# A change to a kernel

A Trainium2 kernel in raw Bass. Each change is traced through the code before it is run; then its result is given, and at the end why.

## The inputs

From the reference program:

~~~python
D_MODEL = 1024
BATCH = 1
SEQ = 256
DEPTH = 2
DEC_BATCH = 8
DEC_SEQ = 4
PAST_LEN = 2048
PAGE_SIZE = 128
N_MIXERS = 2
N_CONV_LAYERS = (DEPTH + N_MIXERS - 1) // N_MIXERS
N_RET_LAYERS = DEPTH // N_MIXERS
CONV_DIM = D_MODEL
CONV_WIDTH = 3
RET_HEADS = 4
RET_DK = D_MODEL // RET_HEADS
RET_DV = 2 * RET_DK
RET_CHUNK = 128
ROPE_BASE = 10000.0
N_MEM = 256
XA_HEADS = 4
XA_DIM = D_MODEL // XA_HEADS
XA_WIDTH = XA_HEADS * XA_DIM
N_GROUPS = 4
EXPERTS_PER_GROUP = 8
N_EXPERTS = N_GROUPS * EXPERTS_PER_GROUP
TOP_K_IN_GROUP = 2
EXPERT_FF = 256
EPS = 1e-6
CONV_MIX_W = 3 * CONV_DIM
CONV_IN = CONV_MIX_W + XA_WIDTH
CONV_OUT_IN = CONV_DIM + XA_WIDTH
RET_MIX_W = 2 * RET_HEADS * RET_DK + 2 * RET_HEADS * RET_DV
RET_IN = RET_MIX_W + XA_WIDTH
RET_OUT_IN = RET_HEADS * RET_DV + XA_WIDTH
kernel_name = 'hybrid_conv_retention_hmoe_step'
_drawn_inputs = setup_inputs
def setup_inputs(seed: int = 0) -> dict:
    key = jax.random.key(seed)
    ks = jax.random.split(key, 24)
    f32 = jnp.float32
    def nrm(k, shape, scale):
        return jax.random.normal(k, shape, f32) * scale
    return {
        'x_prompt': nrm(ks[0], (BATCH, SEQ, D_MODEL), 1.0),
        'x_sample': nrm(ks[1], (DEC_BATCH, DEC_SEQ, D_MODEL), 1.0),
        'state_conv': nrm(ks[2], (N_CONV_LAYERS, DEC_BATCH, CONV_WIDTH - 1, CONV_DIM), 1.0),
        'state_ret': nrm(ks[3], (N_RET_LAYERS, DEC_BATCH, RET_HEADS, RET_DK, RET_DV), 0.25),
        'cache_mem_k': nrm(ks[4], (DEPTH, DEC_BATCH, N_MEM, XA_HEADS, XA_DIM), 1.0),
        'cache_mem_v': nrm(ks[5], (DEPTH, DEC_BATCH, N_MEM, XA_HEADS, XA_DIM), 1.0),
        'mem_prompt': nrm(ks[6], (BATCH, N_MEM, D_MODEL), 1.0),
        'norm_mix': 1.0 + nrm(ks[7], (DEPTH, D_MODEL), 0.02),
        'norm_ffn': 1.0 + nrm(ks[8], (DEPTH, D_MODEL), 0.02),
        'mem_norm': 1.0 + nrm(ks[9], (DEPTH, D_MODEL), 0.02),
        'w_mem_kv': nrm(ks[10], (DEPTH, D_MODEL, 2 * XA_WIDTH), D_MODEL ** -0.5),
        'conv_w_in': nrm(ks[11], (N_CONV_LAYERS, D_MODEL, CONV_IN), D_MODEL ** -0.5),
        'conv_w': nrm(ks[12], (N_CONV_LAYERS, CONV_WIDTH, CONV_DIM), CONV_WIDTH ** -0.5),
        'conv_w_out': nrm(ks[13], (N_CONV_LAYERS, CONV_OUT_IN, D_MODEL), CONV_OUT_IN ** -0.5),
        'ret_w_in': nrm(ks[14], (N_RET_LAYERS, D_MODEL, RET_IN), D_MODEL ** -0.5),
        'ret_gn': 1.0 + nrm(ks[15], (N_RET_LAYERS, RET_HEADS * RET_DV), 0.02),
        'ret_w_out': nrm(ks[16], (N_RET_LAYERS, RET_OUT_IN, D_MODEL), RET_OUT_IN ** -0.5),
        'moe_w_group': nrm(ks[17], (DEPTH, D_MODEL, N_GROUPS), D_MODEL ** -0.5),
        'moe_w_router': nrm(ks[18], (DEPTH, D_MODEL, N_EXPERTS), D_MODEL ** -0.5),
        'moe_w_gate_up': nrm(ks[19], (DEPTH, N_EXPERTS, D_MODEL, 2 * EXPERT_FF), D_MODEL ** -0.5),
        'moe_w_down': nrm(ks[20], (DEPTH, N_EXPERTS, EXPERT_FF, D_MODEL), EXPERT_FF ** -0.5),
        'final_norm': 1.0 + nrm(ks[21], (D_MODEL,), 0.02),
    }
def setup_inputs(seed=0):
    import zlib
    import numpy as np
    out = dict(_drawn_inputs(seed))
    spreads = {}
    factors = {'mem_norm': 2.768, 'ret_gn': 3.099, 'final_norm': 2.752}
    for name, (base, spread) in spreads.items():
        noise = np.random.default_rng([zlib.crc32(name.encode()), seed]).standard_normal(out[name].shape)
        drawn = base * np.exp(spread * noise) if base else spread * noise
        out[name] = __import__('jax').numpy.asarray(drawn.astype(out[name].dtype))
    for name, factor in factors.items():
        out[name] = (out[name] * factor).astype(out[name].dtype)
    return out
~~~

## The kernel

This version passes the check below. Parts that the changes do not touch are left out, as marked.

~~~python
from contextlib import ExitStack
import numpy as np
import concourse.bass as bass
from concourse import mybir
F32 = mybir.dt.float32
I32 = mybir.dt.int32
U32 = mybir.dt.uint32
ALU = mybir.AluOpType
ACT = mybir.ActivationFunctionType
AX = mybir.AxisListType
P = 128
D = 1024
KD = D // P
TP, NB, NS = 256, 8, 4
TD = NB * NS
T = TP + TD
PAST = 2048
NM = 256
H = 4
DV = 512
FF = 256
NE, NG = 32, 4
EPG = NE // NG
EPS = 1e-6
SLOT = 4096
R = 7
SPILL = 6
FILL = 1
CAP = 32
PASSES = -(-T // CAP)
PK = 4
PACKS = NE // PK
SPILL_PE = {"picked": 1, "turned": 2, "gate_up": 3, "gates_turned": 4, "act_turned": 5, "rows": 6}
SPILL_DVE = {"began": 1, "selected": 2, "gated": 3, "x_out": 7, "xt_out": 9, "gates_out": 10, "silu": 11, "act": 12,
             "actT_out": 13, "rows_out": 15, "added": 23}
STEP_PE, STEP_DVE = 14, 22
FIRST = ((0, 2), (2, 4), (4, 8))
PIECE = (0, 0, 1, 1, 2, 2, 2, 2)
BIG = 3.0e38
BLK = [(0, 128), (128, 128), (256, 32)]
# ... lines 41 to 47 stand in the diff
        out += [("gu", (l, i, c)) for c in range(4)]
        if l == 0 and i in MEMORY_IN:
            out.append(("kv1", MEMORY_IN[i]))
        out += [("dn", (l, i, n)) for n in range(2)]
    return out
HOLD = 3
RIN_BLOCKS = (2, 3, 5, 6, 8, 9, 11, 12)
SEQ_B = ([("rin", 0)]
         + [x for h in range(H) for x in [("rin", 3 * h + c) for c in (1, 2, 3)] + [("st", 2 * h + f) for f in range(2)]]
         + [("rin", 13)]
         + [("kc1", c) for c in range(4)] + [("vc1", c) for c in range(4)] + [("rout", c) for c in range(6)])
SEQ = SEQ_A + pack_sequence(0) + SEQ_B + pack_sequence(1)
EXTRA = {("gu", (0, 1, 1)): 0, ("gu", (0, 1, 2)): 4, ("gu", (1, 1, 1)): 1, ("gu", (1, 1, 2)): 2, ("gu", (1, 1, 3)): 3,
         ("gu", (0, 0, 3)): 5, ("gu", (1, 0, 3)): 6,
         ("dn", (1, 2, 1)): 8, ("gu", (1, 3, 0)): 9, ("dn", (0, 2, 1)): 10,
         ("dn", (0, 2, 0)): 11}
# ... lines 64 to 70 stand in the diff
                                      (("gu", (1, 1, 3)), 0), (("gu", (1, 1, 3)), 1)),
                  ("dn", (1, 1, 0)): ((("gu", (1, 1, 2)), 0), (("gu", (1, 0, 3)), 1)),
                  ("dn", (1, 1, 1)): ((("gu", (1, 0, 3)), 2), (("gu", (1, 0, 3)), 3), (("gu", (1, 0, 3)), 4)),
                  ("gu", (1, 3, 1)): ((("dn", (1, 2, 1)), 0), (("gu", (1, 3, 0)), 0))}
BY_HALVES = {("gu", (0, 1, 3)): 0, ("dn", (1, 1, 0)): 1}
HELD_BEFORE = {("dn", (1, 2, 1)): ("gu", (1, 1, 1)), ("gu", (1, 3, 0)): ("gu", (1, 1, 2)),
               ("dn", (0, 2, 1)): ("gu", (0, 1, 1)), ("dn", (0, 2, 0)): ("gu", (0, 1, 2))}
SPLIT = ("gu", (1, 2, 0))
RING = [name for name in SEQ if name not in EXTRA]
for held in range(HOLD + 1):
    RING.insert(RING.index(("rin", 0)) + 1 + R * held, ("held", held))
AT = {name: n for n, name in enumerate(RING)}
LOADS = {name: sum(1 for m in range(n % R, n + 1, R) if RING[m][0] != "held") for n, name in enumerate(RING)}
SPILL_AT = {("dn", (l, PACKS - 1, 1)): l for l in range(2)}
def constant_columns():
    cols = [("ident", P), ("ones", P), ("tri", P), ("cos", T), ("sin", T),
            ("decay", H * 2 * P), ("dmask", TD), ("inner", H * NS), ("tail", 2 * H), ("kvm", 2 * H), ("fold", P),
            ("neghalf", 3), ("thr", PASSES - 1), ("slots", CAP)]
    at, out = 0, {}
    for n, w in cols:
        out[n] = (at, w)
        at += w
    return out, at
def parameter_columns():
    cols = [("mix0", 8), ("mix1", 8), ("ffn0", 8), ("ffn1", 8), ("mem0", 8), ("mem1", 8), ("final", 8),
            ("gn", 16), ("cw", 24), ("eps", 1)]
    at, out = 0, {}
    for n, w in cols:
        out[n] = (at, w)
        at += w
    return out, at
CC, NCC = constant_columns()
PC, NPC = parameter_columns()
def build(nc, a):
    with ExitStack() as ctx:
# ... lines 106 to 108 left out
        def S(name):
            if name not in sems:
                sems[name] = ctx.enter_context(nc.semaphore(name))
            return sems[name]
# ... lines 113 to 126 left out
        def ar(off, n):
            return arena[:, off:off + n]
        def v3(ap, k):
            return ap.rearrange("p (k t) -> p k t", k=k)
        def v4(ap, o, k):
            return ap.rearrange("p (o k n) -> p o k n", o=o, k=k)
        HM1, KTO, VO, SQO, CATO, PHO, QMO = 0, 2048, 4096, 6144, 8448, 15360, 18688
# ... lines 134 to 142 left out
        qx = v3(ar(PHO, 8 * T), 8)
# ... lines 144 to 151 left out
        kept = v3(ar(PHO + 2752, T), 2)
        u_sb = v3(ar(PHO + 2752 + T, T), 2)
# ... lines 154 to 156 left out
        second_w = [v3(ring[:, held + 8 * T + 1024:held + 8 * T + 1536], 4), v3(ar(SQO + 1760, 512), 4)]
        zr = v3(ar(PHO, 4 * T), 4)
        kept_r, u_r, rot2 = v3(ar(PHO + 4 * T, T), 2), v3(ar(PHO + 5 * T, T), 2), ar(PHO + 6 * T, T)
        full = [ar(SQO + 576 + 306 * i, 306) for i in range(2)]
        yc = [ar(SQO + 1188 + 288 * i, T) for i in range(2)]
        stc = v3(ar(PHO + 2304, 128), 8)
        cvp = v3(ar(PHO + 2432, 16), 8)
        cvs = v3(ar(PHO + 2448, 128), 8)
        Pm = [hT_[:, 256 * i:256 * i + 256] for i in range(2)]
        PT = [v3(hT_[:, 512 + 512 * i:1024 + 512 * i], 2) for i in range(2)]
        od = hT_[:, 1536:1792]
        mx, nb_, rs, rr = (small[:, 9 * i:9 * i + 9] for i in range(4))
        qTh, kTh = v3(ar(PHO, 576), 2), v3(ar(PHO + 576, 576), 2)
        vtok = v3(ar(PHO + 2304, 1024), 2)
        s1, on = v3(ar(HM1, 1024), 2), v3(ar(HM1 + 1024, 1024), 2)
        ktail, ST = v3(ar(SQO, 512), 2), ar(SQO + 512, 384)
        rot = ar(SQO + 896, 288)
        dec = CATO + 16 * T
        early = v3(ar(CATO + 2048, KD * T), KD)
        cosr, sinr = ar(SQO + 1184, T), ar(SQO + 1472, T)
        vdec, odec, ocr = ar(dec, 512), ar(dec + 512, 512), ar(dec + 1024, 512)
        kvar = [ar(dec + 1536 + 256 * i, 256) for i in range(2)]
        STd = ar(dec + 2048, TD)
        th = [ar(SQO + 1184 + 288 * i, T) for i in range(2)]
        bn6, mv, gv = small[:, 36:48], small[:, 48:52], small[:, 52:56]
        idle = small[0:1, 62:63]
        nrm = ar(PHO + 2752, 576)
        ms, rstd = nrm[:, 0:288], nrm[:, 288:576]
        ro = [PHO]
        def rt(n, dt=F32):
            x = ar(ro[0], n)
            ro[0] += n
# ... lines 189 to 202 stand in the diff
        cmx, cgt, npf = rt(1), rt(PASSES - 1), rt(1)
        rk = v3(rt(3 * NE), 3)
        router = rt(576)
        wr_sb, lpart = router[:, 0:288], router[:, 288:576]
        ms3, rstd3 = rt(3), rt(3)
        npass = small[:, 60:62].bitcast(I32)
        ROUTE = 1728
        assert ro[0] <= PHO + ROUTE and PHO + ROUTE + 3072 <= 20992
        XGO = CATO + 2048 + SLOT
        htok_ = v3(ar(PHO + ROUTE, 2048), 2)
        htok = [htok_[:, b, :] for b in range(2)]
        htok3 = ar(PHO + ROUTE + 2048, 256)
        yo_, xg_ = [ar(CATO + o, 1024) for o in (2048, 4096)], [ar(CATO + o, 1024) for o in (3072, 5120)]
        onehot = ar(SQO, 3 * P).rearrange("p (b c s) -> p b c s", b=3, c=PK)
        gated = ar(SQO + 384, 3 * P).rearrange("p (b c s) -> p b c s", b=3, c=PK)
        onehot_m, gated_m = v3(ar(SQO, 3 * P), 3), v3(ar(SQO + 384, 3 * P), 3)
        act_, tg = ar(SQO + 768, FF), ar(SQO + 1024, FF)
        actT = v3(ar(SQO + 1280, FF), 2)
        GT = ar(SQO + (KD - 1) * T, T)
        xgT = v3(ar(XGO, 1024), KD)
        xgT_x, xg_x = v3(ar(HM1, 1024), KD), ar(HM1 + 1024, 1024)
        def slot(s):
            return ring[:, s * SLOT:(s + 1) * SLOT]
        def landed(eng, name):
            n = AT[name]
            eng.wait_ge(S(f"landed{n % R}"), 16 * LOADS[name])
            return slot(n % R)
        def beside(name):
            half, waves = SLOT // 2, CC["cos"][0]
            return {0: (ar(CATO, half), ar(CATO + 4608, 1536), ar(CATO + 4096, 512)),
                    1: (ar(KTO, half), ar(VO, half)),
# ... lines 234 to 236 left out
                    5: (ar(PHO + ROUTE + 2304, 1536), ar(KTO + 1024, 1024), ar(SQO + 768, 1536)),
# ... lines 238 to 243 left out
        def first_half():
            waves = CC["cos"][0]
            return ar(PHO + ROUTE + 2304, 1536), cst[:, waves + 1088:waves + 1600]
# ... lines 247 to 272 left out
        def wait_used(eng, name):
            k, c = name
            if k in ("gu", "dn"):
                l, i, part = c
                eng.wait_ge(S("gu_sum" if k == "gu" else "y_sum"), (4 if k == "gu" else 2) * (PACKS * l + i) + part + 1)
                return
            sem, v = {"kv0": ("kv_sum", 2 * (c + 1)), "kv1": ("kv_sum", 8 + 2 * (c + 1)),
# ... lines 280 to 299 left out
            return c % 2 == 0 and c + 2 < OUT_CHUNKS[i]
        def out_order(i):
            order = [("t3", 0), ("t1", 0), ("t2", 0), ("t4", 0)]
            for c in range(OUT_CHUNKS[i] - 1):
                for what in OUT_STEPS:
                    order.append((what, c))
                    if what in BESIDE and turns_next(i, c):
                        order.append((BESIDE[what], c // 2 + 1))
            return order + [("tile", o) for o in range(4, KD)]
        OUT_ORDER = [{key: n + 1 for n, key in enumerate(out_order(i))} for i in range(2)]
        RIN_FIRST = CIN_MIXED + len(OUT_ORDER[0])
        OUT_FIRST = (CIN_MIXED, RIN_FIRST + 4 + 5 * len(RIN_BLOCKS))
        def out_mixed(i, what, c):
            return OUT_FIRST[i] + OUT_ORDER[i][(what, c)]
        def tile_done(i, o):
            if o >= 4:
                return out_mixed(i, "tile", o)
            return out_mixed(i, "x21" if o < 2 else "x12", OUT_CHUNKS[i] - 2)
        def projected(i, c, p):
            return (0, 7 * 3 + 4, 7 * 3 + 4 + 7 * 5 + 4)[i] + 7 * c + p
        OUT_PRODUCT = {"p7": 1, "p1": 2, "p2": 3, "p6": 4, "p5": 5, "p4": 6, "p3": 7}
        def out_summed(i, what, c):
            return (0, 3 * 3 + 5 * len(RIN_BLOCKS))[i] + 3 * c + {"s3": 1, "s1": 2, "s4": 3}[what]
        def out_kept(i, c):
            return (CIN_KEPT, CIN_KEPT + 3 + 3 * len(RIN_BLOCKS))[i] + c + 1
        def out_quarter(i, c, q):
            return v4(slot(AT[(("cout", "rout")[i], c)] % R)[:, q * quarter:(q + 1) * quarter], 2, 4)
        def out_turned(i, b):
            at = ((CATO + 16 * T, KTO), (SQO, PHO + ROUTE, CATO))[i][b]
            return [v3(ar(at + 2 * T * n, 2 * T), 4) for n in range(4)]
        def out_banks():
            return [v3(bank[b][:, 0:T], 2) for b in (3, 2, 1, 4)]
# ... lines 332 to 338 stand in the diff
            return RIN_FIRST + 4 + 5 * RIN_BLOCKS.index(c) + ("c11", "u3", "c22", "c21", "c12").index(what) + 1
        def rin_kept(what, c):
            return CIN_KEPT + 3 + 3 * RIN_BLOCKS.index(c) + ("p1", "u2", "p5").index(what) + 1
        def rin_summed(what, c):
            return 3 * 3 + 5 * RIN_BLOCKS.index(c) + {"s3": 1, "s2": 3, "s1": 4, "s4": 5}[what]
        def rin_quarter(c, q):
            w = slot(AT[("rin", c)] % R)[:, q * quarter:(q + 1) * quarter]
            return [v3(w[:, 512 * o:512 * o + 512], 4) for o in range(2)]
        def rin_whole(c, q):
            return slot(AT[("rin", c)] % R)[:, q * quarter:(q + 1) * quarter]
        def quad_banks(h):
            return bank[4:8] if h == H - 1 else bank[0:4]
        def block_banks(c):
            return [v3(bank[b][:, 0:T], 2) for b in ((0, 1, 7, 4) if c % 3 == 2 else (0, 1, 2, 3))]
        def cin_quarter(c, q):
            return v4(slot(AT[("cin", c)] % R)[:, q * quarter:(q + 1) * quarter], 2, 4)
        def cin_banks(c):
            return [v3(bank[4 * (c % 2) + n][:, 0:T], 2) for n in range(4)]
        @block.sync
        def _(sp):
            sp.dma_start(par[:, :], a["par"]).then_inc(S("par_in"), 16)
            half = SLOT // 2
            for q, (k0, k1) in enumerate(FIRST):
                sp.dma_start(memT[:, k0:k1, :], a["memT"][:, k0:k1, :]).then_inc(S(f"mem_in{q}"), 16)
                sp.dma_start(slot(0)[:, 256 * k0:256 * k1], a["wkv"][0][:, 256 * k0:256 * k1]) \
                  .then_inc(S(f"first_keys{q}"), 16)
            sp.dma_start(cst[:, 0:2 * P], a["cst"][:, 0:2 * P]).then_inc(S("ones_in"), 16)
            def source(name):
                k, c = name
                if k in ("kv0", "kv1"):
                    return a["wkv"][4 * int(k[2]) + c]
                if k in ("kc0", "kc1", "vc0", "vc1"):
                    return a[k[0] + "c"][4 * int(k[2]) + c]
                if k in ("gu", "dn"):
                    l, i, part = c
                    return a[k][((4 if k == "gu" else 2) * (PACKS * l + i)) + part]
                return a[k][c]
            def spill(L):
                sp.wait_ge(S(f"npass{L}"), 1)
                more = sp.value_load(npass[0:1, L:L + 1], min_val=0, max_val=PASSES - 1)
                with sp.If(more > 0):
                    sp.wait_ge(S("y_added"), KD * PACKS * (L + 1))
                    with sp.Fori(0, more) as p:
                        with sp.Fori(0, PACKS) as i:
                            sp.wait_ge(S(f"spill_dve{L}"), p * (STEP_DVE * PACKS) + i * STEP_DVE + SPILL_DVE["began"])
                            for j in range(SPILL):
                                src = a["gu"][bass.ds(i * 4 + (L * 4 * PACKS + j), 1)] if j < 4 else \
                                    a["dn"][bass.ds(i * 2 + (L * 2 * PACKS + j - 4), 1)]
# ... lines 387 to 435 left out
            for name in RING:
                for other, part in PARTS_AHEAD_OF.get(name, ()):
                    load_part(other, part)
                if name == ("gu", (1, 0, 0)):
# ... lines 440 to 470 left out
        def _(pe):
# ... lines 472 to 648 left out
            def partial_logits(i, k):
# ... lines 650 to 653 left out
                pe.matmul(bank[6][0:NG + NE, 0:T], wr[:, k, :], xT[:, k, :], start=(k == 0), stop=(k == KD - 2),
# ... lines 655 to 678 left out
            def partial_sums(i):
                E = NG + NE
# ... lines 681 to 687 left out
            def last_sums(i):
                E, k = NG + NE, KD - 1
# ... lines 690 to 698 left out
            def route(i):
                for _ in range(FILL):
# ... lines 701 to 719 left out
            def picked_decode():
                for m in range(4):
                    r = slice(32 * m, 32 * m + 32)
                    pe.matmul(bank[X_BANKS[m]][:, 0:256], onehot_m[r, 2, :], htok3[r, :], start=True, stop=False,
                              skip_group_check=True)
            def picked_prompt(m):
                for b in range(2):
                    mm = pe.matmul(bank[X_BANKS[m]][:, 0:256], onehot_m[:, b, :], htok[b][:, m * 256:(m + 1) * 256],
                                   start=False, stop=(b == 1), skip_group_check=True)
                return mm
            def gate_up_landed(L, i, c):
                name = ("gu", (L, i, c))
# ... lines 732 to 740 left out
            def down_landed(L, i, n):
                name = ("dn", (L, i, n))
# ... lines 743 to 762 left out
                        mm = pe.matmul(out if n == 0 else v3(out, 2), actT[:, f, 32 * e:32 * e + 32],
                                       wv[2 * e + f] if n == 0 else wv[:, 2 * e + f], start=(f == 0), stop=(f == 1),
                                       skip_group_check=True)
                return mm
            def down_quarter(s, w):
                wv = w.rearrange("p (s e f n) -> p s e f n", s=2, e=PK, f=2)
                for f in range(2):
                    for e in range(PK):
                        mm = pe.matmul(bank[6 - s][32 * e:32 * e + 32, 0:256], actT[:, f, 32 * e:32 * e + 32],
                                       wv[:, s, e, f, :], start=(f == 0), stop=(f == 1), skip_group_check=True)
                return mm
            def turn_gates():
                for b, (t0, n) in enumerate(BLK):
                    mm = pe.transpose(bank[7][:, t0:t0 + n], gated_m[0:n, b, :], C("ident", n)[:, 0:n])
                return mm
            def turn_act():
                for f in range(2):
                    mm = pe.transpose(bank[3][:, f * P:(f + 1) * P], act_[:, f * P:(f + 1) * P], C("ident"))
                return mm
            def turn_picked(n, src):
                for k in range(4):
                    mm = pe.transpose(bank[n][:, k * P:(k + 1) * P], src[:, (4 * n + k) * P:(4 * n + k + 1) * P],
                                      C("ident"))
                return mm
            def spread(L, o, b):
                return pe.matmul(bank[b][:, 0:T], yo_[L][:, o * P:(o + 1) * P], GT, start=True, stop=True)
            def experts(L):
                def pick(i):
                    pe.wait_ge(S("selected"), PACKS * L + i + 1)
                    if i >= 2:
                        pe.wait_ge(S("y_out_a"), PACKS * L + i - 1)
                        pe.wait_ge(S("y_out_d"), PACKS * L + i - 1)
# ... lines 795 to 805 stand in the diff
                        if o == 0:
                            pe.wait_ge(S("y_out_a"), PACKS * L + i + 1)
                        if o == 0 and i:
                            pe.wait_ge(S("y_added"), KD * PACKS * L + KD * i)
                        if o == 4:
                            pe.wait_ge(S("y_out_d"), PACKS * L + i + 1)
                        if o == 6 and L == 1 and i == PACKS - 1:
                            pe.wait_ge(S("y_out_a"), 2 * PACKS + 1)
                        if o == 1 and i != PACKS - 2:
                            pe.wait_ge(S("actT_out"), PACKS * L + min(i + 2, PACKS))
                        if o >= 3:
                            pe.wait_ge(S("y_added"), KD * PACKS * L + KD * i + o - 2)
                        spread(L, o, SPREAD[i == PACKS - 2][o % 3]).then_inc(S("spread"), 1)
                def last_quarters():
                    i = PACKS - 1
                    pe.wait_ge(S("last_half"), 16)
                    down_quarter(0, slot(AT[RING[-1]] % R)).then_inc(S("y_sum"), 1)
                    down_quarter(1, landed(pe, RING[-1])).then_inc(S("y_sum"), 1)
                    combine(i, (4, 5))
                    pe.wait_ge(S("squares_added"), 6)
                    final_sums((0,), "squared", KD * NORM["final"])
# ... lines 827 to 834 stand in the diff
                        more = pe.value_load(npass[0:1, L:L + 1], min_val=0, max_val=PASSES - 1)
                    if i >= 2:
                        pe.wait_ge(S("y_added"), KD * PACKS * L + KD * (i - 1))
                    for c in range(4):
                        if c < 2:
                            pe.wait_ge(S("xt_out_a"), 4 * (PACKS * L + i) + 2 * c + 2)
                        if c == 2:
                            pe.wait_ge(S("xt_out_d"), PACKS * L + i + 1)
                        if c == 2 and i == PACKS - 1:
                            combine(i - 1, range(0, 5))
# ... lines 845 to 850 stand in the diff
                        pick(i + 1)
                    if i == 0:
                        pe.wait_ge(S(f"npass{L}"), 1)
                    if L == 0 and i in MEMORY_IN:
                        j = 2 * MEMORY_IN[i]
                        if j:
                            pe.wait_ge(S("kv1_out"), j)
                        memory_kv(1, j)
                        memory_kv(1, j + 1)
                    pe.wait_ge(S("gated"), PACKS * L + i + 1)
                    if i:
                        pe.wait_ge(S("gt_out"), PACKS * L + i)
                    turn_gates().then_inc(S("gt_turned"), 1)
                    if L == 0 and i in MEMORY_IN:
                        pe.wait_ge(S("kv1_out"), 2 * MEMORY_IN[i] + 2)
                    pe.wait_ge(S("act_ready"), PACKS * L + i + 1)
                    turn_act().then_inc(S("act_turned"), 1)
                    if i and i < PACKS - 1:
                        combine(i - 1)
                    if i + 1 < PACKS:
                        turn_x(i + 1)
                    pe.wait_ge(S("actT_out"), PACKS * L + i + 1)
                    for n in range(2):
                        if i == PACKS - 1 and L == 1 and n == 1:
                            last_quarters()
                            break
                        down_half(n, down_landed(L, i, n)).then_inc(S("y_sum"), 1)
                        if i == PACKS - 1:
                            combine(i, range(4 * n, 4 * n + 4))
                with pe.If(more > 0):
                    pe.wait_ge(S("y_added"), KD * PACKS * L + KD * PACKS)
                    with pe.Fori(0, more) as p:
                        with pe.Fori(0, PACKS) as i:
                            it = p * PACKS + i
                            pe.wait_ge(S(f"spill_dve{L}"), it * STEP_DVE + SPILL_DVE["selected"])
                            picked_decode()
                            for m in range(4):
                                mm = picked_prompt(m)
                            mm.then_inc(S(f"spill_pe{L}"), 1)
                            pe.wait_ge(S(f"spill_dve{L}"), it * STEP_DVE + SPILL_DVE["x_out"])
                            turn_picked(0, xg_x)
                            turn_picked(1, xg_x).then_inc(S(f"spill_pe{L}"), 1)
# ... lines 893 to 1181 left out
        def _(act):
# ... lines 1183 to 1202 left out
            def keep_out(i):
                top, side, third, fifth = out_banks()
                for c in range(OUT_CHUNKS[i] - 1):
# ... lines 1206 to 1208 left out
                    act.activation(out_u[i], top, ACT.Copy).then_inc(S("kept"), 1)
            def residual_squares(i):
                keep_out(i)
                for k in range(KD):
                    if k:
                        rows_out(i, k - 1)
                    if k == KD - 1:
                        act.wait_ge(S("partial"), (KD - 1) * (i + 1))
                        act.activation(lpart[0:NG + NE, :], bank[6][0:NG + NE, 0:T], ACT.Copy) \
# ... lines 1218 to 1284 left out
            def route(i):
# ... lines 1286 to 1294 left out
                for b in range(3):
                    act.activation(g4[:, b, :], lg4[:, b, :], ACT.Exp, bias=ng[:, b:b + 1],
                                   scale=rstd3[:, b:b + 1], accum_out=gs[:, b:b + 1]).then_inc(S("gate_exps"), 1)
                act.wait_ge(S("gate_maxima"), 2 * i + 2)
                for b in range(3):
                    act.activation(e8[:, b, :], em8[:, b, :], ACT.Exp, bias=ne[:, b:b + 1],
                                   scale=rstd3[:, b:b + 1], accum_out=es[:, b:b + 1]).then_inc(S("gate_exps"), 1)
            def experts(L):
                xg, yo = xg_[L], yo_[L]
                def picked_out(i):
                    for m in (0, 2):
                        act.wait_ge(S("x_picked"), 4 * PACKS * L + 4 * i + m + 1)
                        act.activation(xg[:, m * 256:(m + 1) * 256], bank[X_BANKS[m]][:, 0:256], ACT.Copy) \
                           .then_inc(S("xg_out_a"), 1)
                def turned_out(i):
                    act.wait_ge(S("xg_turned"), 2 * PACKS * L + 2 * i + 1)
                    for k in range(4):
                        act.activation(xgT[:, k, :], bank[0][:, k * P:(k + 1) * P], ACT.Copy,
                                       scale=G(f"ffn{L}")[:, k:k + 1]).then_inc(S("xt_out_a"), 1)
                picked_out(0)
                turned_out(0)
                for i in range(PACKS):
# ... lines 1317 to 1321 left out
                    if i + 1 < PACKS:
                        picked_out(i + 1)
                    if L == 0 and i in MEMORY_IN:
                        memory_ahead(2 * MEMORY_IN[i], 2 * MEMORY_IN[i] + 1)
# ... lines 1326 to 1329 left out
                    if i + 1 < PACKS:
                        turned_out(i + 1)
# ... lines 1332 to 1435 left out
        def _(dve):
# ... lines 1437 to 1535 left out
            def residual(i):
                V_(dve.memset(lg4, 0.0))
                top, side, third, fifth = out_banks()
                for c in range(OUT_CHUNKS[i] - 1):
# ... lines 1540 to 1557 left out
                    dve.tensor_tensor(out_u[i], out_u[i], third, ALU.add).then_inc(S("mixing"), 1)
                    dve.wait_ge(S("mixing"), out_mixed(i, "w", c))
                    dve.tensor_tensor(both, both, out_u[i].unsqueeze(2).to_broadcast([P, 2, 2, half_t]), ALU.add) \
# ... lines 1561 to 1581 left out
                       .then_inc(S("mixing"), 1)
                    for k in {4: (1,), 5: (2, 3), 6: (4, 5, 6), 7: ()}[o]:
                        add_square(f"ffn{i}", T, k)
            def route(i):
                dve.wait_ge(S("logits"), i + 1)
                V_(dve.tensor_reduce(gmax, rlg, AX.X, ALU.max))
                V_(dve.tensor_tensor(pen, rlg, gmax.unsqueeze(2).to_broadcast([P, 3, NG]), ALU.is_equal))
                V_(dve.scalar_tensor_tensor(out=pen, in0=C("slots")[:, 0:NG].unsqueeze(1).to_broadcast([P, 3, NG]),
                                            scalar=-float(NE + 1), in1=pen, op0=ALU.add, op1=ALU.mult))
                V_(dve.tensor_reduce(gf, pen, AX.X, ALU.min))
                V_(dve.tensor_tensor(pen, pen, gf.unsqueeze(2).to_broadcast([P, 3, NG]), ALU.not_equal))
                V_(dve.scalar_tensor_tensor(out=lem, in0=pen.unsqueeze(3).to_broadcast([P, 3, NG, EPG]), scalar=-BIG,
                                            in1=rle.rearrange("p b (g e) -> p b g e", g=NG),
                                            op0=ALU.mult, op1=ALU.add))
                lemf = lem.rearrange("p b g e -> p b (g e)")
                for b in range(3):
                    dve.max(em8[:, b, :], lemf[:, b, :]).then_inc(S("top"), 1)
                for b in range(3):
                    dve.wait_ge(S("top"), 3 * i + b + 1)
                    ins = dve.max_index(ei8[:, b, :], em8[:, b, :], lemf[:, b, :])
                V_(ins)
                V_(dve.tensor_scalar(ef, ei8[:, :, 0:2], 1.0, None, ALU.add))
                V_(dve.tensor_tensor(oh, C("slots").unsqueeze(1).unsqueeze(1).to_broadcast([P, 3, 2, NE]),
                                     ef.unsqueeze(3).to_broadcast([P, 3, 2, NE]), ALU.is_equal))
                dve.tensor_tensor(M, oh[:, :, 0, :], oh[:, :, 1, :], ALU.add).then_inc(S("chosen"), 1)
                dve.tensor_copy(lg4[:, 0:2, :], rlg[:, 0:2, :])
                dve.tensor_copy(lg4[0:TD, 2, :], rlg[0:TD, 2, :]).then_inc(S("chosen"), 1)
                dve.wait_ge(S("chosen"), 2 * i + 1)
                dve.wait_ge(S("ranks"), i + 1)
                ranks = v3(bank[5][:, 0:4 * NE], 4)
                dve.scalar_tensor_tensor(out=rk[:, 0:2, :], in0=ranks[:, 0:2, :], scalar=1.0, in1=M[:, 0:2, :],
                                         op0=ALU.add, op1=ALU.mult)
# ... lines 1614 to 1625 stand in the diff
                V_(dve.tensor_tensor(fr, pe2[:, :, 0], pe2[:, :, 1], ALU.add))
                V_(dve.tensor_tensor(fr, fr, gs, ALU.mult))
                V_(dve.reciprocal(fr, fr))
                V_(dve.tensor_scalar(fr, fr, 0.5, None, ALU.mult))
                V_(dve.tensor_tensor(pe2, pe2, fr.unsqueeze(2).to_broadcast([P, 3, 2]), ALU.mult))
                for k in range(2):
                    V_(dve.tensor_tensor(prod[:, :, k, :], oh[:, :, k, :],
                                         pe2[:, :, k].unsqueeze(2).to_broadcast([P, 3, NE]), ALU.mult))
                V_(dve.tensor_tensor(Gm, prod[:, :, 0, :], prod[:, :, 1, :], ALU.add))
            def passes_known(i):
                dve.wait_ge(S("counted"), i + 1)
                V_(dve.tensor_reduce(cmx[0:1, :], bank[4][0:1, 0:NE], AX.X, ALU.max))
                V_(dve.tensor_scalar(cgt[0:1, :], C("thr")[0:1, :], cmx[0:1, 0:1], None, ALU.is_lt))
                V_(dve.tensor_reduce(npf[0:1, :], cgt[0:1, :], AX.X, ALU.add))
                dve.tensor_copy(npass[0:1, i:i + 1], npf[0:1, :]).then_inc(S(f"npass{i}"), 1)
            def chosen_slots(e):
                return dve.tensor_tensor(onehot, C("slots").unsqueeze(1).unsqueeze(1).to_broadcast([P, 3, PK, CAP]),
                                         rk[:, :, bass.ds(e, PK)].unsqueeze(3).to_broadcast([P, 3, PK, CAP]),
                                         ALU.is_equal)
            def slot_gates(e):
                return dve.tensor_tensor(gated, onehot,
                                         Gm[:, :, bass.ds(e, PK)].unsqueeze(3).to_broadcast([P, 3, PK, CAP]), ALU.mult)
            def silu_up(done):
                done(dve.scalar_tensor_tensor(out=tg, in0=tg, scalar=1.0, in1=bank[2][:, 0:FF],
                                              op0=ALU.add, op1=ALU.mult))
                return dve.tensor_tensor(act_, tg, bank[2][:, FF:2 * FF], ALU.mult)
            def add_rows(o, b):
                return dve.tensor_tensor(xT[:, o, :], xT[:, o, :], bank[b][:, 0:T], ALU.add)
            def gained_rows(L, n, dst):
                g = G(f"ffn{L}")[:, 4 * n:4 * n + 4].unsqueeze(2).to_broadcast([P, 4, P])
                return dve.tensor_tensor(dst[:, 4 * n:4 * n + 4, :], v3(bank[n][:, :], 4), g, ALU.mult)
            def experts(L):
                xg, yo = xg_[L], yo_[L]
                def select(i):
                    chosen_slots(PK * i).then_inc(S("selected"), 1)
                def gates(i):
                    dve.wait_ge(S("selected"), PACKS * L + i + 1)
                    slot_gates(PK * i).then_inc(S("gated"), 1)
                def picked_out(i):
                    for m in (1, 3):
                        dve.wait_ge(S("x_picked"), 4 * PACKS * L + 4 * i + m + 1)
                        dve.tensor_copy(xg[:, m * 256:(m + 1) * 256], bank[X_BANKS[m]][:, 0:256]).then_inc(S("xg_out_d"), 1)
                def turned_out(i):
                    dve.wait_ge(S("xg_turned"), 2 * PACKS * L + 2 * i + 2)
                    gained_rows(L, 1, xgT).then_inc(S("xt_out_d"), 1)
                def add_pack(i, part=range(KD)):
                    for o in part:
# ... lines 1673 to 1682 stand in the diff
                for i in range(PACKS):
                    if i == PACKS - 1:
                        dve.wait_ge(S(f"npass{L}"), 1)
                        more = dve.value_load(npass[0:1, L:L + 1], min_val=0, max_val=PASSES - 1)
                    if i == PACKS - 1:
                        add_pack(i - 1)
                    dve.wait_ge(S("tanh"), PACKS * L + i + 1)
                    silu_up(lambda ins: V_(ins)).then_inc(S("act_ready"), 1)
                    if i + 1 < PACKS:
                        picked_out(i + 1)
                    dve.wait_ge(S("act_turned"), PACKS * L + i + 1)
                    dve.tensor_copy(actT, v3(bank[3][:, 0:FF], 2)).then_inc(S("actT_out"), 1)
                    if i and i < PACKS - 1:
                        add_pack(i - 1)
                    if i + 1 < PACKS:
                        turned_out(i + 1)
                        dve.wait_ge(S("gt_turned"), PACKS * L + i + 1)
                        gates(i + 1)
                    if i + 2 < PACKS:
                        dve.wait_ge(S("gated"), PACKS * L + i + 2)
                        select(i + 2)
                    if i == PACKS - 1:
                        add_pack(i, range(4))
                    if i == PACKS - 1 and L == 1:
                        for k in range(1, 4):
                            dve.wait_ge(S("squared"), KD * NORM["final"] + k + 1)
                            ins = dve.tensor_tensor(hT[:, 0, :], hT[:, 0, :], hT[:, k, :], ALU.add)
                            if k < 3:
                                V_(ins)
                        ins.then_inc(S("squares_added"), 1)
                    dve.wait_ge(S("y_sum"), 2 * PACKS * L + 2 * i + 2)
                    if i == PACKS - 1 and L == 1:
# ... lines 1715 to 1718 left out
                with dve.If(more > 0):
                    dve.wait_ge(S("y_added"), KD * PACKS * L + KD * PACKS)
                    dve.memset(cmx[0:1, :], 0.0).then_inc(S(f"spill_dve{L}"), 1)
                    with dve.Fori(0, more) as p:
                        dve.tensor_scalar(rk, rk, -float(CAP), None, ALU.add).then_inc(S(f"spill_shift{L}"), 1)
                        with dve.Fori(0, PACKS) as i:
# ... lines 1725 to 1727 left out
                            dve.wait_ge(S(f"spill_dve{L}"), it * STEP_DVE + SPILL_DVE["selected"])
# ... lines 1729 to 2017 left out
        def _(pool):
# ... lines 2019 to 2036 left out
            def route(i):
# ... lines 2038 to 2041 left out
                for c in range(OUT_CHUNKS[i] - 1):
                    other_sums(i, c)
                    if c == 0:
                        pool.wait_ge(S("router_in"), 16 * (i + 1))
                        pool.tensor_tensor(v3(wr_sb, KD), v3(wr_sb, KD),
                                           G(f"ffn{i}").unsqueeze(2).to_broadcast([P, KD, NG + NE]), ALU.mult) \
# ... lines 2048 to 2163 left out
def lay_out(x):
# ... lines 2165 to 2199 left out
    o["wr"] = np.ascontiguousarray(w.reshape(2, KD, P, NG + NE).transpose(0, 2, 1, 3).reshape(2, P, KD * 36))
    o["gu"] = np.ascontiguousarray(x["moe_w_gate_up"].reshape(2, PACKS, PK, 4, 2, P, 2 * FF)
# ... lines 2202 to 2205 left out
    o["dn"] = w.reshape(4 * PACKS, P, SLOT)
# ... lines 2207 to 2230 left out
~~~

## The check

Each version is built for the chip and then run in the instruction-level simulator with its race detector on. The run must end, and the outputs must be finite and agree with the reference within bounds. A version can fail by a data race, a semaphore race, a deadlock, NaN or inf, wrong values, a read of memory that it has not written, or a refusal by the build. The simulator fills memory that was never written with NaN and refuses most reads of bytes that still belong to an earlier tile. The race detector takes semaphore waits and drains, with what follows from them, as order. Queue order serves between TensorE's matmuls and transposes, except in the row-tile case below; on another engine it does not order a compute instruction's write after an earlier compute instruction's read, whatever the distance. It also counts as data races, when nothing orders them, two engines on one PSUM bank and 32-partition quadrant, reads included; two matmuls from different row tiles of one tiling mode into one bank and quadrant; and two Pool instructions in which different Q7 cores both read or both write the same 16 partitions, the cores being counted from each operand's start partition. A wait on an engine's compute instruction covers its earlier compute instructions. Most reads of SBUF or PSUM bytes last written under another tensor's name are refused, padding included.

## Change 1, to the kernel above

~~~diff
--- before.py
+++ after.py
@@ -41,7 +41,7 @@
 LOGG = [float(np.log1p(-np.exp2(-5.0 - h))) for h in range(H)]
 SEQ_A = ([("kv0", c) for c in range(4)] + [("cin", c) for c in range(8)] + [("kc0", c) for c in range(4)]
          + [("vc0", c) for c in range(4)] + [("cout", c) for c in range(4)])
-MEMORY_IN = {1: 0, 2: 1, 4: 2, 5: 3}
+MEMORY_IN = {2: 0, 4: 1, 5: 2, 6: 3}
 def pack_sequence(l):
     out = []
     for i in range(PACKS):
@@ -64,7 +64,7 @@
 PARTS_AHEAD_OF = {("dn", (0, 0, 0)): ((("gu", (0, 1, 2)), 0), (("gu", (0, 0, 3)), 0)),
                   ("gu", (0, 1, 0)): ((("gu", (0, 1, 1)), 0), (("gu", (0, 1, 1)), 1)),
                   ("gu", (0, 1, 3)): ((("gu", (0, 0, 3)), 1), (("gu", (0, 1, 2)), 1)),
-                  ("kv1", 0): ((("gu", (0, 0, 3)), 2), (("gu", (0, 1, 1)), 2)),
+                  ("dn", (0, 1, 0)): ((("gu", (0, 0, 3)), 2), (("gu", (0, 1, 1)), 2)),
                   ("gu", (0, 3, 0)): ((("dn", (0, 2, 1)), 0), (("dn", (0, 2, 1)), 1),
                                       (("dn", (0, 2, 0)), 0), (("dn", (0, 2, 0)), 1)),
                   ("gu", (1, 0, 0)): ((("gu", (1, 1, 1)), 0), (("gu", (1, 1, 1)), 1), (("gu", (1, 0, 3)), 0),
@@ -189,14 +189,15 @@
             return x if dt == F32 else x.bitcast(dt)
         rlx = v3(bank[0][:, 0:120], 3)
         rlg, rle = rlx[:, :, 0:NG], rlx[:, :, NG:NG + NE]
+        lem = rt(96).rearrange("p (b g e) -> p b g e", b=3, g=NG)
+        pen, ef, gf = v3(rt(12), 3), v3(rt(6), 3), rt(3)
+        ro[0] = PHO + 256
         em8, e8 = (v3(rt(24), 3) for _ in range(2))
         ei8 = v3(rt(24, U32), 3)
         g4, lg4 = v3(rt(12), 3), v3(rt(12), 3)
-        gmax, gf, ng, ne, gs, es, fr = (rt(3) for _ in range(7))
-        pen = v3(rt(12), 3)
-        lem = rt(96).rearrange("p (b g e) -> p b g e", b=3, g=NG)
-        ef, pe2, idxf = (v3(rt(6), 3) for _ in range(3))
-        assert ro[0] == PHO + 243
+        gmax, ng, ne, gs, es, fr = (rt(3) for _ in range(6))
+        pe2 = v3(rt(6), 3)
+        assert ro[0] == PHO + 376
         oh = rt(192).rearrange("p (b k e) -> p b k e", b=3, k=2)
         prod = rt(192).rearrange("p (b k e) -> p b k e", b=3, k=2)
         M, Gm = v3(rt(96), 3), v3(rt(96), 3)
@@ -332,7 +333,7 @@
         LAST_BANKS = (1, 4, 2, 3)
         TOKEN_TILE = 0
         token_bank = bank[LAST_BANKS[TOKEN_TILE]]
-        out_u = (v3(ar(PHO + 2752 + T, T), 2), v3(ar(PHO + 243, T), 2))
+        out_u = (v3(ar(PHO + 2752 + T, T), 2), v3(ar(PHO + 376, T), 2))
         def rin_count(c, p):
             return sum(7 if d in RIN_BLOCKS else 4 for d in range(c)) + p
         def rin_mixed(what, c):
@@ -795,11 +796,20 @@
                     picked_decode()
                     for m in range(4):
                         picked_prompt(m).then_inc(S("x_picked"), 1)
+                def turn_half(i, n):
+                    pe.wait_ge(S("xg_out_a"), 2 * PACKS * L + 2 * i + n + 1)
+                    pe.wait_ge(S("xg_out_d"), 2 * PACKS * L + 2 * i + n + 1)
+                    turn_picked(n, xg_[L]).then_inc(S("xg_turned"), 1)
                 def turn_x(i):
                     for n in range(2):
-                        pe.wait_ge(S("xg_out_a"), 2 * PACKS * L + 2 * i + n + 1)
-                        pe.wait_ge(S("xg_out_d"), 2 * PACKS * L + 2 * i + n + 1)
-                        turn_picked(n, xg_[L]).then_inc(S("xg_turned"), 1)
+                        turn_half(i, n)
+                def first_rows():
+                    pe.wait_ge(S("selected"), PACKS * L + 1)
+                    picked_decode()
+                    for m in range(3):
+                        picked_prompt(m).then_inc(S("x_picked"), 1)
+                    turn_half(0, 0)
+                    picked_prompt(3).then_inc(S("x_picked"), 1)
                 def combine(i, part=range(KD)):
                     pe.wait_ge(S("gt_out"), PACKS * L + i + 1)
                     for o in part:
@@ -827,8 +837,7 @@
                     combine(i, (6, 7))
                     final_sums(range(4, KD), "squared", KD * NORM["final"]).then_inc(S("final_sum"), 1)
                 pe.wait_ge(S("htok_scaled"), 3 * (L + 1))
-                pick(0)
-                turn_x(0)
+                first_rows()
                 for i in range(PACKS):
                     if i == PACKS - 1:
                         pe.wait_ge(S(f"npass{L}"), 1)
@@ -845,6 +854,8 @@
                         if c == 3 and i == PACKS - 1:
                             combine(i - 1, range(5, KD))
                         gate_up_chunk(c, gate_up_landed(L, i, c), xgT).then_inc(S("gu_sum"), 1)
+                        if i == 0 and c == 0:
+                            turn_half(0, 1)
                     if i == 0:
                         count_chosen()
                     if i + 1 < PACKS:
@@ -1614,12 +1625,13 @@
                 V_(dve.tensor_copy(M[:, 2, :], ranks[:, 3, :]))
                 V_(dve.scalar_tensor_tensor(out=rk[:, 2, :], in0=ranks[:, 2, :], scalar=1.0, in1=M[:, 2, :],
                                             op0=ALU.add, op1=ALU.mult))
-            def gates_known(i):
+            def maxima_known(i):
                 dve.wait_ge(S("rstd_tok"), i + 1)
                 dve.scalar_tensor_tensor(out=ng, in0=gmax, scalar=-1.0, in1=rstd3, op0=ALU.mult, op1=ALU.mult) \
                    .then_inc(S("gate_maxima"), 1)
                 dve.scalar_tensor_tensor(out=ne, in0=em8[:, :, 0], scalar=-1.0, in1=rstd3, op0=ALU.mult, op1=ALU.mult) \
                    .then_inc(S("gate_maxima"), 1)
+            def gates_known(i):
                 dve.wait_ge(S("gate_exps"), 6 * i + 6)
                 V_(dve.reciprocal(es, es))
                 V_(dve.tensor_tensor(pe2, e8[:, :, 0:2], es.unsqueeze(2).to_broadcast([P, 3, 2]), ALU.mult))
@@ -1673,10 +1685,11 @@
                         dve.wait_ge(S("spread"), KD * PACKS * L + KD * i + o + 1)
                         add_rows(o, SPREAD[i == PACKS - 2][o % 3]).then_inc(S("y_added"), 1)
                 select(0)
+                maxima_known(L)
+                picked_out(0)
+                turned_out(0)
                 gates_known(L)
                 gates(0)
-                picked_out(0)
-                turned_out(0)
                 dve.wait_ge(S("gated"), PACKS * L + 1)
                 select(1)
                 passes_known(L)
~~~

### Trace

1. Hunks in order.
- `MEMORY_IN` moves the kv1 chunks from packs 1, 2, 4, 5 to 2, 4, 5, 6, which touches ring order, `kv_sum` and `kv1_out`.
- The `PARTS_AHEAD_OF` key `("kv1", 0)` becomes `("dn", (0, 1, 0))`.
- Routing scratch: `lem`, `pen`, `ef`, `gf` start at PHO+0, the rest starts at PHO+256, `idxf` is gone, and `oh` starts at PHO+376.
- `out_u[1]` moves from PHO+243 to PHO+376.
- PE: `turn_half` and `first_rows` are new. Picks 0..2 run first, then the turn into bank 0, then pick 3.
- PE: `turn_half(0, 1)` into bank 1 runs after gate/up chunk 0 of pack 0.
- DVE: `maxima_known` is split from `gates_known`. The order becomes select, maxima, picked_out, turned_out, gates_known, gates.

2. Ring, layer 0. The old order was gu000, gu001, gu002, dn000, dn001, gu010, gu013, kv1 0, dn010. The new one has dn010 straight after gu013. The part loads keyed to kv1 0 are now keyed to dn010, which holds the same position, so SP issues them after the same loads. Had the old key stayed, they would have come after pack 2's gu. `gu(0,3,0)` drops from position 15 to 14, counted from gu000 at 0, and kv1 0 lands at 13. It reuses the slot of position 6, gu013, which PE consumes in pack 1. No cycle forms there. There are still four kv1 entries in the sequence, so `rin 0`, the held entries, `SPILL_AT` and everything in layer 1 keep their positions.

3. Does PE consume in ring order? In pack 2 the order is gu chunks, `memory_kv(1, 0)` and `(1, 1)`, then down, and `pack_sequence` puts kv1 between gu and dn. For pack 2, j = 0 and the wait is skipped. For pack 4, j = 2, for pack 5, j = 4, and for pack 6, j = 6. The later waits on `kv1_out` are 2, 4, 6, 8. The ACT code uses the same dictionary through `memory_ahead(2 * MEMORY_IN[i], ...)`. Pack 6 is PACKS-2, and its `combine(i - 1)` is combine(5), with `SPREAD[False]` like the earlier packs. The special `SPREAD[True]` belongs to combine(6) in iteration 7, after `kv1_out` ≥ 8 has been waited for. The bodies of `memory_kv` and `memory_ahead` are left out.

4. Does kv1 output collide with parts in KTO or VO? gu(0,0,3) has a part at `KTO + 1024` and is read in pack 0. kv1 now writes in pack 2 or later, which moves away from that reader. The layer 1 user of index 1 (KTO, VO) is untouched.

5. Scratch sum. `lem` 96 + `pen` 12 + `ef` 6 + `gf` 3 = 117, below 256. From 256: 48 → 304, `ei8` 24 → 328, `g4`, `lg4` 24 → 352, six threes → 370, `pe2` → 376. The assert holds. Then `oh` → 568, `prod` → 760, `M`, `Gm` → 952, `cmx` 1 + `cgt` 8 + `npf` 1 → 962, `rk` → 1058, `router` → 1634, two threes → 1640. If nothing unseen sits between, this is at most 1728. `idxf` appears in no printed line.

6. Do the shifted buffers alias something live? `wr_sb` is now PHO+1058..1346, formerly 925..1213. Both lie in T-wide tiles 3 and 4 of `qx`, and both lie in `zr[3]` and `kept_r`. `lpart` 1346..1634 touches tiles 4 and 5, as 1213..1501 did. So a wait sized per tile still covers them.
`out_u[1]` is now 376..664, tiles 1 and 2 instead of 0 and 1. Is tile 2 still read? `out_turned(1, 1)` writes from PHO+ROUTE, that is `qx` tiles 6 and 7, in the first turn steps of the same projection, so the last head's queries must be dead there already. `zr` precedes the projection too. The exact waits are left out. `lg4`'s memset at 340..352 is in tile 1, and it sits at the start of `residual`, so the same argument applies with the same hidden waits.
In `residual(1)`, `out_u[1]` overlaps `oh` and `prod`, which DVE writes only later, `oh` in `route` and `prod` in `gates_known`. It does not overlap `lg4` (ends at 352) or `wr_sb`. This is why it had to move: at 243 it would have met `lg4`.

7. PE/ACT/DVE handshake, L = 0. PE waits `selected` ≥ 1 and issues the four decode picks with start=True, then prompt picks 0, 1, 2, giving `x_picked` = 3. ACT copies m = 0 at `x_picked` ≥ 1, DVE copies m = 1 at ≥ 2. `turn_half(0, 0)` waits `xg_out_a` ≥ 1 and `xg_out_d` ≥ 1 and reads xg columns 0..511, exactly m = 0 and 1. Pick 3 makes `x_picked` = 4. ACT's m = 2 needs 3, DVE's m = 3 needs 4. PE's wait for `xg_out_d` ≥ 1 does not need pick 3, so no cycle.
ACT reaches `picked_out(0)` only after `route`, which waits for `gate_maxima` 2. DVE now issues both increments before `picked_out(0)`. Left in `gates_known`, they would have deadlocked.

8. Chunk 0 waits `xt_out_a` ≥ 2, fed by `xg_turned` ≥ 1. Then `turn_half(0, 1)` waits 2 and 2, both met by the copies above, giving `xg_turned` = 2. Chunk 1 waits `xt_out_a` ≥ 4, and chunk 2 waits `xt_out_d` ≥ 1, fed by DVE at `xg_turned` ≥ 2. For L = 1 the bases are 64 for `x_picked` 4·8·... corrected: 4·PACKS·L = 32 for `x_picked` and 16 for `xg_turned`; the pattern is equal. Everything terminates.

9. Banks. The turns write bank 0 with m = 2 possibly uncopied and m = 3's group open. A bank 0 in X_BANKS[2] or [3] would be a race or a lost partial sum. `X_BANKS` is left out. From printed use: bank 2 is gate/up, 3 the turned act, 7 the gates, 4 the count that `passes_known` reads around pick(1), and 5 and 6 the down output, which matches pick's `y_out` waits. That suggests {0, 1, 5, 6}, with order unseen. If the order is ascending, bank 0 is m = 0 and already copied when the turn starts. Bank 1 is turned only after all four copies. The open gate/up group in bank 2 is not touched by `first_mm` in bank 1, since per the Trainium skill's PSUM page the cleared zero region is one bank.
Bank 0 also held the logits. DVE's last read of them is the `lg4` copies in `route`, before `select(0)`, and a wait on `selected` covers its earlier instructions.

10. Is `onehot` safe? `select(1)` overwrites it after DVE has waited `x_picked` ≥ 4 and `gated` ≥ 1. `gates(0)` still waits `selected`. `maxima_known` reads `gmax` and `em8` after `V_` and `top` waits, and `rstd3` after `rstd_tok`. `gates_known` waits all six `gate_exps`, which also cover ACT's reads of `ng` and `ne`. `es`, `fr`, `pe2` do not overlap `lem`.

11. Weighing: no printed line fails. The riskiest access is `turn_half(0, 0)` into bank 0 before picks 2 and 3 are copied. The line bounding it is the `xg_out_a`/`xg_out_d` wait, given that bank 0 belongs to m = 0 or 1. Second are the moved scratch words against hidden waits. The forecast is a pass, and a data race is the likeliest alternative.

Verdict before the run: it passes the check (chance of passing: 73 in 100).

### Result

The version passed the check.

## Why change 1 passed

A near version deadlocked:

~~~text
DeadlockException: Deadlock detected!
simulate(): machine quiescent with 17 timeline(s) still parked — deadlock:
  core 0 I-142: parked on SemWait { wait: SyncWait { sync_type: semaphore, id: 130, ant_name: Some("gu_sum"), wait_mode: sem_ge_imm, wait_value: Some(1), wait_reg: None }, receive_overhead_ns: 0 }
  core 0 I-1828: parked on SemWait { wait: SyncWait { sync_type: semaphore, id: 187, ant_name: Some("xg_out_a"), wait_mode: sem_ge_imm, wait_value: Some(1), wait_reg: None }, receive_overhead_ns: 12 }
[cut]
~~~

From that version to this one:

~~~diff
--- before.py
+++ after.py
@@ -65,5 +65,5 @@
                   ("gu", (0, 1, 0)): ((("gu", (0, 1, 1)), 0), (("gu", (0, 1, 1)), 1)),
                   ("gu", (0, 1, 3)): ((("gu", (0, 0, 3)), 1), (("gu", (0, 1, 2)), 1)),
-                  ("kv1", 0): ((("gu", (0, 0, 3)), 2), (("gu", (0, 1, 1)), 2)),
+                  ("dn", (0, 1, 0)): ((("gu", (0, 0, 3)), 2), (("gu", (0, 1, 1)), 2)),
                   ("gu", (0, 3, 0)): ((("dn", (0, 2, 1)), 0), (("dn", (0, 2, 1)), 1),
                                       (("dn", (0, 2, 0)), 0), (("dn", (0, 2, 0)), 1)),
@@ -1626,5 +1626,5 @@
                 V_(dve.scalar_tensor_tensor(out=rk[:, 2, :], in0=ranks[:, 2, :], scalar=1.0, in1=M[:, 2, :],
                                             op0=ALU.add, op1=ALU.mult))
-            def gates_known(i):
+            def maxima_known(i):
                 dve.wait_ge(S("rstd_tok"), i + 1)
                 dve.scalar_tensor_tensor(out=ng, in0=gmax, scalar=-1.0, in1=rstd3, op0=ALU.mult, op1=ALU.mult) \
@@ -1632,4 +1632,5 @@
                 dve.scalar_tensor_tensor(out=ne, in0=em8[:, :, 0], scalar=-1.0, in1=rstd3, op0=ALU.mult, op1=ALU.mult) \
                    .then_inc(S("gate_maxima"), 1)
+            def gates_known(i):
                 dve.wait_ge(S("gate_exps"), 6 * i + 6)
                 V_(dve.reciprocal(es, es))
@@ -1685,4 +1686,5 @@
                         add_rows(o, SPREAD[i == PACKS - 2][o % 3]).then_inc(S("y_added"), 1)
                 select(0)
+                maxima_known(L)
                 picked_out(0)
                 turned_out(0)
~~~

The place most easily broken is the new DVE order. ACT's `route` does `act.wait_ge(S("gate_maxima"), 2 * i + 2)` before it reaches `picked_out(0)`. In this version `maxima_known(L)` stands ahead of DVE's `picked_out(0)` and `turned_out(0)`, so both increments come first.

In the near version they were inside `gates_known`, behind `picked_out(0)` and `turned_out(0)`. DVE already stops in `picked_out(0)`, at `x_picked` ≥ 4: PE issues pick 3 only after `turn_half(0, 0)`, which needs `xg_out_a` ≥ 1, and ACT gives that only after `gate_maxima`. The wait of `turned_out(0)` for `xg_turned` ≥ 2 lies behind the same `xg_out_a`. The message shows I-1828 parked on `xg_out_a` ≥ 1, likely PE's `turn_half(0, 0)`. I-142, parked on `gu_sum` ≥ 1, is likely SP waiting to refill the first gate/up slot, since chunk 0 never ran.

The moved key guards a second cycle, which the message does not name. Under `("kv1", 0)`, part 2 of `("gu", (0, 0, 3))` would follow all of pack 2's gate/up loads. `("gu", (0, 2, 1))` reuses the slot of `("dn", (0, 0, 0))`, which PE reads only after chunk 3 of pack 0. `("dn", (0, 1, 0))` brings the part in earlier. That cycle alone was not run.

The deciding rule comes from the code: an increment must not sit behind a wait that depends on it.

The trace in hindsight. Step 7 decided it: "Left in `gates_known`, they would have deadlocked" is the near version's cycle. Step 8 corrects its own base of 64 to 4·8 = 32. Step 2 placed the old key's part loads "after pack 2's gu" but did not follow that to a cycle: gu021, counted from gu000 at 0, is load 10 and needs the slot of load 3, dn000. Step 9 guessed the order of `X_BANKS`, and steps 3 and 6 leaned on left-out bodies and waits. The pass settles these for the check: no bank conflict and no race on the moved scratch was reported. It settles nothing about the chip.

To carry over. When consumer work is moved ahead of a block that also raises a semaphore, check whether another engine needs that increment to feed the moved work. When a ring entry that keys side loads moves, check that those loads still come before the first slot refill that depends on their reader.
